# A change to a kernel

A Trainium2 kernel in raw Bass. Each change is traced through the code before it is run; then its result is given, and at the end why.

## The inputs

From the reference program:

~~~python
D_MODEL = 1024
BATCH = 1
SEQ = 1024
DEPTH = 1
EPS = 1e-6
SSD_EXPAND = 2
SSD_D_INNER = SSD_EXPAND * D_MODEL
SSD_HEAD_DIM = 64
SSD_N_HEADS = SSD_D_INNER // SSD_HEAD_DIM
SSD_N_GROUPS = 4
SSD_D_STATE = 128
SSD_GN = SSD_N_GROUPS * SSD_D_STATE
SSD_CONV_DIM = SSD_D_INNER + 2 * SSD_GN
SSD_CONV_WIDTH = 5
SSD_CHUNK = 128
DT_MIN = 0.001
DT_MAX = 0.1
ATTN_N_HEADS = 16
ATTN_N_KV_HEADS = 4
ATTN_HEAD_DIM = 64
ATTN_Q_DIM = ATTN_N_HEADS * ATTN_HEAD_DIM
ATTN_KV_DIM = ATTN_N_KV_HEADS * ATTN_HEAD_DIM
ATTN_WINDOW = 128
ATTN_BLOCK = 128
D_FF = -(-8 * D_MODEL // (3 * 256)) * 256
IN_SIZES = (SSD_D_INNER, SSD_CONV_DIM, SSD_N_HEADS, SSD_N_HEADS,
            ATTN_Q_DIM, ATTN_KV_DIM, ATTN_KV_DIM, D_MODEL, D_MODEL)
IN_PROJ_DIM = sum(IN_SIZES)
kernel_name = 'hybrid_ssd_swa_gated_encoder'
_drawn_inputs = setup_inputs
def setup_inputs(seed: int = 0) -> dict:
    key = jax.random.key(seed)
    ks = jax.random.split(key, 20)
    f32 = jnp.float32
    nrm = lambda k, shape, s: jax.random.normal(k, shape, f32) * s
    gain = lambda k, n: 1.0 + 0.05 * jax.random.normal(k, (DEPTH, n), f32)
    def dt_bias(k):
        u = jax.random.uniform(k, (DEPTH, SSD_N_HEADS), f32)
        dt = jnp.exp(u * (np.log(DT_MAX) - np.log(DT_MIN)) + np.log(DT_MIN))
        return dt + jnp.log(-jnp.expm1(-dt))
    def a_log(k):
        return jnp.log(jax.random.uniform(k, (DEPTH, SSD_N_HEADS), f32, 1.0, 16.0))
    return {
        'x': jax.random.normal(ks[0], (BATCH, SEQ, D_MODEL), f32),
        'pre_mix_norm': gain(ks[1], D_MODEL),
        'w_in': nrm(ks[2], (DEPTH, D_MODEL, IN_PROJ_DIM), D_MODEL ** -0.5),
        'conv_w': nrm(ks[3], (DEPTH, SSD_CONV_WIDTH, SSD_CONV_DIM), SSD_CONV_WIDTH ** -0.5),
        'conv_b': nrm(ks[4], (DEPTH, SSD_CONV_DIM), 0.02),
        'dt_bias_f': dt_bias(ks[5]),
        'dt_bias_b': dt_bias(ks[6]),
        'A_log_f': a_log(ks[7]),
        'A_log_b': a_log(ks[8]),
        'D_skip': 1.0 + 0.1 * jax.random.normal(ks[9], (DEPTH, SSD_N_HEADS), f32),
        'ssd_norm': gain(ks[10], SSD_D_INNER),
        'w_ssd_proj': nrm(ks[11], (DEPTH, SSD_D_INNER, D_MODEL), SSD_D_INNER ** -0.5),
        'attn_sink': nrm(ks[12], (DEPTH, ATTN_N_HEADS), 0.5),
        'w_attn_proj': nrm(ks[13], (DEPTH, ATTN_Q_DIM, D_MODEL), ATTN_Q_DIM ** -0.5),
        'w_out': nrm(ks[14], (DEPTH, D_MODEL, D_MODEL), D_MODEL ** -0.5),
        'post_mix_norm': gain(ks[15], D_MODEL),
        'pre_ffn_norm': gain(ks[16], D_MODEL),
        'w_ffn_in': nrm(ks[17], (DEPTH, D_MODEL, 2 * D_FF), D_MODEL ** -0.5),
        'w_ffn_out': nrm(ks[18], (DEPTH, D_FF, D_MODEL), D_FF ** -0.5),
        'post_ffn_norm': gain(ks[19], D_MODEL),
    }
def setup_inputs(seed=0):
    import zlib
    import numpy as np
    out = dict(_drawn_inputs(seed))
    spreads = {}
    factors = {'attn_sink': 5.284}
    for name, (base, spread) in spreads.items():
        noise = np.random.default_rng([zlib.crc32(name.encode()), seed]).standard_normal(out[name].shape)
        drawn = base * np.exp(spread * noise) if base else spread * noise
        out[name] = __import__('jax').numpy.asarray(drawn.astype(out[name].dtype))
    for name, factor in factors.items():
        out[name] = (out[name] * factor).astype(out[name].dtype)
    return out
~~~

## The kernel

This version passes the check below. Parts that the changes do not touch are left out, as marked.

~~~python
from contextlib import ExitStack
import concourse.bass as bass
from concourse import mybir
ALU = mybir.AluOpType
ACT = mybir.ActivationFunctionType
F32 = mybir.dt.float32
F32R = mybir.dt.float32r
AX_X = mybir.AxisListType.X
ds = bass.ds
P = 128
EPS = 1e-6
HEAD = 64
STATE = 128
CHUNK = 128
# ... lines 15 to 17 left out
def hybrid_encoder_layer(nc, x, pre_mix_norm, w_in, conv_w, conv_b, dt_bias_f, dt_bias_b, A_log_f, A_log_b,
                         D_skip, ssd_norm, w_ssd_proj, attn_sink, w_attn_proj, w_out, post_mix_norm,
                         pre_ffn_norm, w_ffn_in, w_ffn_out, post_ffn_norm, out):
    _, L, D = x.shape
    KT = D // P
    NT = L // CHUNK
    taps, conv_dim = conv_w.shape[1:]
    pad = taps // 2
    inner = w_ssd_proj.shape[1]
    H = D_skip.shape[1]
# ... lines 28 to 30 left out
    NI = inner // P
# ... lines 32 to 36 left out
    F = w_ffn_out.shape[1]
    FT = F // P
    FK = [KT] + 2 * [(FT - KT) // 2]
    FK0 = [0, KT, KT + (FT - KT) // 2]
    HALF = 512
    SCALE = HEAD ** -0.5
    c_z, c_xbc = 0, inner
    c_dt = c_xbc + conv_dim
    c_q = c_dt + 2 * H
    c_k = c_q + q_dim
# ... lines 47 to 53 stand in the diff
    for name, n, per in stages:
        U0[name], O0[name], NU[name] = u, o, n
# ... lines 56 to 63 stand in the diff
    w_ssd = w_ssd_proj[0].rearrange("(j k p) n -> p j k n", p=P, k=KT)
    w_mix = w_out[0].rearrange("(k p) n -> p k n", p=P)
    w_f1 = w_ffn_in[0].rearrange("(k p) n -> p k n", p=P)
    w_f2 = w_ffn_out[0].rearrange("(k p) n -> p k n", p=P)
    w_at = w_attn_proj[0].rearrange("(g r i p) n -> r g p i n", g=KV // 2, r=2, i=QR)
    x_rows = x[0].rearrange("(t p) d -> t p d", p=P)
    out_rows = out[0].rearrange("(t p) d -> t p d", p=P)
# ... lines 71 to 77 left out
    proj_d = dram("proj_d", [P, KT, L])
    ffn_d = dram("ffn_d", [P, KT, L])
    x1_d = dram("x1_d", [NT, P, D])
    cum_d = dram("cum_d", [G, NT, 2, R, CHUNK])
    top = [16512]
    def at(name, shape, off, dt=F32):
        return nc.alloc_sbuf_tensor_at(name, shape, dt, offset=off)
# ... lines 85 to 91 left out
    ident = const("ident", [P, P])
# ... lines 93 to 97 left out
    norm_a = const("norm_a", [P, D])
    norm_off = top[0]
    norm_b = const("norm_b", [P, D])
# ... lines 101 to 107 left out
    stat = const("stat", [P, 2, 8])
# ... lines 109 to 115 left out
    late = top[0]
# ... lines 117 to 120 left out
    base = top[0]
    K = 1024
    act_hi = at("act_hi", [P, KT, L], base, F32R)
    act_lo = at("act_lo", [P, KT, L], base + 32 * K, F32R)
# ... lines 125 to 175 left out
    y_sq = [at(f"y_sq{j}", [P, L], base + (144 + 4 * j) * K) for j in range(2)]
    y_lo = at("y_lo", [P, NI, L], base, F32R)
    y_hi = at("y_hi", [P, NI, L], base + 64 * K, F32R)
    yscale = at("yscale", [P, L], late)
# ... lines 180 to 199 stand in the diff
            sems[name] = nc.alloc_semaphore(name)
        return sems[name]
    def wait(eng, name, value):
        if not (isinstance(value, int) and value <= 0):
            eng.wait_ge(S(name), value)
    def pairs(eng, n, step, first=0, peel=False):
        if peel:
            step(0, 0)
            step(1, 1)
            first = 2
        turns = (n - first) // 2
        if turns > 0:
            with eng.Fori(0, turns) as i:
                for j in range(2):
                    step(i * 2 + (first + j), (first + j) % 2)
        for t in range(first + 2 * max(turns, 0), n):
            step(t, t % 2)
# ... lines 217 to 222 left out
    def skewed(eng, n, parts, lead=0):
        depth = max(lag for _, lag in parts)
        lead = max(lead, depth + depth % 2)
        for s in range(lead):
            for part, lag in parts:
                if 0 <= s - lag < n:
                    part(s - lag, (s - lag) % 2)
        with eng.Fori(0, (n - lead) // 2) as i:
            for j in range(2):
                for part, lag in parts:
                    part(i * 2 + (lead + j - lag), (lead + j - lag) % 2)
        for s in range(n, n + depth):
            for part, lag in parts:
                if s - lag < n:
                    part(s - lag, (s - lag) % 2)
# ... lines 238 to 246 left out
    with block:
        @block.sync
        def _(sp):
# ... lines 250 to 253 left out
            def w_plain(src, first):
                def load(v, p, t):
                    slot_free(v, p)
                    sp.dma_start(wraw[p][:, 0:KT, :], src[:, :, ds(t * P + first, P)]).then_inc(landed(p), 64)
                return load
# ... lines 259 to 273 left out
            def w_ffn_part(v, p, t, j):
                slot_free(v, p)
                sp.dma_start(wraw[p][:, 0:FK[j], :], w_f2[:, FK0[j]:FK0[j] + FK[j], ds(t * P, P)]).then_inc(landed(p), 64)
# ... lines 277 to 320 left out
            with sp.Fori(0, NT) as b:
                for j in range(KV):
                    src = w_plain(w1, (c_z if j < 2 else c_gate) + (j % 2) * P)
# ... lines 324 to 370 left out
            for j in range(2):
                wait(sp, f"y_stored{j}", 16 + 8 * G * NT)
                wait(sp, f"stored{j}", ST["attn end"])
# ... lines 374 to 379 left out
            def merge_load(t):
                wait(sp, "merge_out", t)
# ... lines 382 to 384 left out
            with sp.Fori(1, KT) as t:
                for j in range(2):
                    w_ssd_half(t * 2 + (U0["ssd"] + j), (U0["ssd"] + j) % 2, t, j)
# ... lines 388 to 428 stand in the diff
            pool.sem_inc(S("c_read_pool"), 2)
            pool.sem_inc(S("seg_b_done"), 1)
            pool.sem_inc(S("xdt_done"), 4)
# ... lines 432 to 434 left out
            def step(ins):
                step.n += 1
                ins.then_inc(S("const_step"), 1)
# ... lines 438 to 440 left out
            gp.memset(ident[:], 0.0).then_inc(S("const_step"), 1)
# ... lines 442 to 472 left out
            def store(dst, buf, done, n0=0):
                def s(t, p):
                    pool.wait_ge(S(done), t + (n0 + 1))
                    pool.dma_start(dst(t), buf[p][:]).then_inc(S(f"stored{p}"), 16)
                return s
# ... lines 478 to 504 left out
            with pool.Fori(0, G) as g:
                def back(i, p):
# ... lines 507 to 510 left out
                    gp.tensor_tensor(h_tmp[:], h_back[:, ds(c + 1, 1), :].rearrange("p c (r e) -> p (c r) e", e=HEAD),
                                     wide(heads(dec, 1, c, g), HEAD), ALU.mult).then_inc(S("h_decayed"), 1)
                pairs(pool, NT, back)
                def fwd_a(c, p):
# ... lines 515 to 521 left out
                    gp.tensor_tensor(cdec[p][:, 1, :, :], cdec[p][:, 1, :, :], cin[p][:].unsqueeze(1).to_broadcast((P, R, CHUNK)),
                                     ALU.mult).then_inc(S("c_read_pool"), 1)
                    pool.wait_ge(S("xtok_done"), n + 2)
                    for d in range(2):
                        gp.tensor_tensor(xdt[p][:, d, :, :], xtok[p][:], wide(heads(dtok, d, c, g), HEAD), ALU.mult
                                         ).then_inc(S("xdt_done"), 1)
                    gp.tensor_tensor(xend[p][:], xtok[p][:], wide(heads(wend, 0, c, g), HEAD), ALU.mult
                                     ).then_inc(S("xdt_done"), 1)
                pairs(pool, NT, fwd_a)
                for j in range(2):
# ... lines 532 to 551 stand in the diff
            def w_hi(v, p, kt=KT):
                act.wait_ge(S(f"w_landed{p}"), (v - p) * 32 + 64)
                wait(act, "mm_done", v - 1)
                sc.copy(whi[p][:, 0:kt, :], wraw[p][:, 0:kt, :]).then_inc(S("w_hi_done"), 1)
            def ahead(name, work, n=None, first=0):
# ... lines 557 to 561 left out
            def unit_done(name, t, per=1):
                act.wait_ge(S("mm_done"), t * per + (U0[name] + per))
            def out_ps(name, p):
                return pair_of(O0[name] + p)
# ... lines 566 to 568 left out
            def sq_x(t, p):
                act.wait_ge(S(f"tile_landed{p}"), (t - p) * 8 + 16)
                sc.activation(junk[:], x_t[p][:], ACT.Square, accum_out=stat[:, p, 0:1]).then_inc(S("n_squared"), 1)
                act.wait_ge(S("n_mean"), t + 1)
                sc.activation(stat[:, p, 2:3], stat[:, p, 1:2], ACT.Sqrt).then_inc(S("n_root"), 1)
# ... lines 574 to 578 left out
            HH = 2 * H
            w_hi(1, 1)
            act.wait_ge(S("small_landed"), 16 * (4 + taps + 2 + 2 + 1))
            act.wait_ge(S("mm_done"), 1)
# ... lines 583 to 589 left out
            sc.copy(dtok[:], ps[:, 4, :].rearrange("p (c d h) -> p d c h", c=NT, d=2)).then_inc(S("dt_tok"), 1)
            sc.copy(atok[:].rearrange("p c d h -> p (c d h)"), ps[:, 5, :]).then_inc(S("dt_tok"), 1)
# ... lines 592 to 607 left out
                sc.copy(praw[p][:, pad:pad + L], out_ps("xbc", p).rearrange("p a l -> p (a l)")).then_inc(S("moved"), 1)
# ... lines 609 to 645 left out
            def exps(b, j):
                q = j % 2
                act.wait_ge(S("max_done"), b * KV + (j + 1))
                for r in range(QR):
                    sc.activation(prob[q][:, r, :], prob[q][:, r, :], ACT.Exp, bias=soft[:, q, 2, r:r + 1], scale=SCALE,
                                  accum_out=soft[:, q, 3, r:r + 1]).then_inc(S("exp_done"), 1)
# ... lines 652 to 685 left out
            with act.Fori(0, G) as g:
# ... lines 687 to 695 left out
                def fwd_exp(c, p):
# ... lines 697 to 704 left out
                    sc.copy(xtok[p][:].rearrange("p r e -> p (r e)"), ps[:, 0, :]).then_inc(S("xtok_done"), 1)
                    act.wait_ge(S("fwd_state"), n + 1)
                    sc.copy(btok[p][:], ps[:, 1, 0:STATE]).then_inc(S("fwd_btok"), 1)
# ... lines 708 to 725 left out
            def y_hi_step(t, q):
# ... lines 727 to 730 left out
                sc.activation(y_sq[q % 2][:], y_raw[q][:], ACT.Square).then_inc(S("y_squared"), 1)
            fours(act, NI, y_hi_step)
            act.wait_ge(S("sq_mean"), 1)
            sc.activation(yscale[:], yscale[:], ACT.Sqrt).then_inc(S("y_root"), 1)
# ... lines 735 to 767 stand in the diff
                act.wait_ge(S("h2_turned"), t + 1)
# ... lines 769 to 775 stand in the diff
                sc.activation(gact[:], pair_of(O0["ffn_in"]).rearrange("p a l -> p (a l)"), ACT.Silu).then_inc(S("g_done"), 1)
            w_hi(U0["ffn_in"] + 1, (U0["ffn_in"] + 1) % 2)
            with act.Fori(0, FT - 1) as t:
                f_step(t)
                w_hi(t * 2 + (U0["ffn_in"] + 2), U0["ffn_in"] % 2)
                w_hi(t * 2 + (U0["ffn_in"] + 3), (U0["ffn_in"] + 1) % 2)
# ... lines 782 to 784 left out
            act.wait_ge(S("mm_done"), U0["ffn_out"])
            act.wait_ge(S("gact_read"), FT + 1)
            for half in range(2):
# ... lines 788 to 791 left out
                if half == 0:
                    split_f(f_hi, 0, FT)
                else:
                    act.wait_ge(S("mm_done"), U0["ffn_out"] + 3 * KT)
                    split_f(f_hi, KT, FT)
# ... lines 797 to 803 stand in the diff
                    ffn_hi(t, p, 2)
                    if not last:
                        ffn_hi(t, p, 3)
                    ffn_work(t, p)
                    if not last:
                        ffn_hi(t, p, 4)
                if half == 0:
                    for t in range(2):
                        ffn_step(t, t)
# ... lines 813 to 822 stand in the diff
            dve.sem_inc(S("c_read_dve"), 2)
            dve.sem_inc(S("y_gated"), 2)
            for name in ("seg_f_done", "o_moved", "attn_gated", "gact_read", "h_fwd_done", "back_x", "gm_done",
                         "h_back_done", "h2_lo_done"):
                dve.sem_inc(S(name), 1)
            def w_low(v, p, kt=KT):
                dve.wait_ge(S("w_hi_done"), v + 1)
                ve.tensor_tensor(wlo[p][:, 0:kt, :], wraw[p][:, 0:kt, :], whi[p][:, 0:kt, :].bitcast(F32), ALU.subtract
                                 ).then_inc(S("w_lo_done"), 1)
# ... lines 832 to 837 left out
            def out_ps(name, p):
                return pair_of(O0[name] + p)
            w_low(0, 0)
            dve.wait_ge(S("norm_landed"), 16)
            def mean(dst, src, done):
                ve.tensor_scalar(dst, src, 1.0 / D, EPS, ALU.mult, ALU.add).then_inc(S(done), 1)
            def x_norm(t, p):
                dve.wait_ge(S("n_squared"), t + 1)
                mean(stat[:, p, 1:2], stat[:, p, 0:1], "n_mean")
                dve.wait_ge(S("n_root"), t + 1)
                ve.reciprocal(stat[:, p, 3:4], stat[:, p, 2:3]).then_inc(S("n_rstd"), 1)
# ... lines 849 to 852 left out
            def h_low(t, p):
                dve.wait_ge(S("h_hi_done"), t + 1)
                cols = ds(t * CHUNK, CHUNK)
                ve.tensor_tensor(act_lo[:, :, cols], ps[:, 2 * p:2 * p + 2, :].rearrange("p a (b l) -> p (a b) l", l=CHUNK),
                                 act_hi[:, :, cols].bitcast(F32), ALU.subtract).then_inc(S("h_done"), 1)
            skewed(dve, NT, [(x_norm, 0), (h_low, 1)])
            HH = 2 * H
# ... lines 860 to 998 left out
            with dve.Fori(0, G) as g:
# ... lines 1000 to 1039 left out
                def fwd_b(c, p):
# ... lines 1041 to 1054 left out
                    ve.tensor_tensor(h_fwd[1 - p][:].rearrange("p r e -> p (r e)"), ps[:, 3, :],
                                     h_tmp[:].rearrange("p r e -> p (r e)"), ALU.add).then_inc(S("h_fwd_done"), 1)
# ... lines 1057 to 1067 left out
            dve.wait_ge(S("stored0"), ST["attn end"])
            dve.wait_ge(S("stored1"), ST["attn end"])
            def y_low_step(t, q):
                dve.wait_ge(S("y_hi_done"), t + 1)
                ve.scalar_tensor_tensor(y_lo[:, ds(t, 1), :].rearrange("p t l -> p (t l)"), y_raw[q][:], ncol[:, ds(t, 1)],
                                        y_hi[:, ds(t, 1), :].rearrange("p t l -> p (t l)").bitcast(F32),
                                        ALU.mult, ALU.subtract).then_inc(S("y_lo_done"), 1)
            fours(dve, NI, y_low_step)
            dve.wait_ge(S("sq_summed"), NI)
# ... lines 1077 to 1081 left out
            def merge_out(t, p):
                dve.wait_ge(S("mm_done"), t * 2 + (U0["ssd"] + 2))
                dve.wait_ge(S("merge_landed"), t * 32 + 32)
                mout = merged[:, ds(t, 1), :].rearrange("p t l -> p (t l)")
                ve.tensor_tensor(mout, out_ps("ssd", p).rearrange("p a l -> p (a l)"), yscale[:], ALU.mult
                                 ).then_inc(S("merge_step"), 1)
                dve.wait_ge(S("merge_step"), t * 2 + 1)
                ve.tensor_tensor(mout, mout, mga[:], ALU.mult).then_inc(S("merge_step"), 1)
                dve.wait_ge(S("merge_step"), t * 2 + 2)
                ve.tensor_tensor(mout, mout, mat[:], ALU.add).then_inc(S("merge_out"), 1)
            def merge_step(t, p):
                w_low(t * 2 + (U0["ssd"] + 2), U0["ssd"] % 2)
                merge_out(t, p)
                w_low(t * 2 + (U0["ssd"] + 3), (U0["ssd"] + 1) % 2)
# ... lines 1096 to 1109 stand in the diff
                    dve.wait_ge(S("n_root"), t + (n0 + NT + 1))
                    ve.reciprocal(stat[:, p, 3:4], stat[:, p, 2:3]).then_inc(S("n_rstd"), 1)
# ... lines 1112 to 1142 stand in the diff
                ve.tensor_tensor(f_act[:, ds(t, 1), :].rearrange("p t l -> p (t l)"),
                                 pair_of(O0["ffn_in"] + 1).rearrange("p a l -> p (a l)"), gact[:], ALU.mult
                                 ).then_inc(S("gact_read"), 1)
            w_low(U0["ffn_in"] + 1, (U0["ffn_in"] + 1) % 2)
            with dve.Fori(0, FT - 1) as t:
                w_low(t * 2 + (U0["ffn_in"] + 2), U0["ffn_in"] % 2)
# ... lines 1149 to 1153 left out
            for half in range(2):
                def low_f(hi, k0, k1, half=half):
                    cols = slice(half * HALF, (half + 1) * HALF)
                    with dve.Fori(k0, k1) as k:
                        dve.wait_ge(S("f_hi_done"), k + (half * FT + 1))
                        ve.tensor_tensor(f_lo[:, ds(k, 1), cols], f_act[:, ds(k, 1), cols], hi[:, ds(k, 1), :].bitcast(F32),
                                         ALU.subtract).then_inc(S("f_lo_done"), 1)
# ... lines 1161 to 1164 left out
                def ffn_low(t, p, half=half, last=False):
                    for j in ((2,) if last else (2, 3, 4)):
                        w_low(t * 3 + (U0["ffn_out"] + 3 * KT * half + j), (U0["ffn_out"] + p + j) % 2, FK[j % 3])
                if half == 0:
                    for t in range(2):
                        ffn_low(t, t)
# ... lines 1171 to 1181 stand in the diff
            for name in ("p_turned", "pv_done"):
                pe.sem_inc(S(name), 1)
            for name in ("x_read", "back_state", "fwd_state", "y_done"):
                pe.sem_inc(S(name), 2)
            def product(dst, p, ks, moving, first=True, last=True, ready=None, kt=KT):
                for k in ks:
                    if ready:
                        ready(k)
                    begin, end = first and k == 0, last and k == kt - 1
                    ins = None
                    for h, d in enumerate(dst):
                        mh, ml = moving(h, k)
                        te.matmul(d, whi[p][:, k, :], mh, start=begin, stop=False)
                        te.matmul(d, whi[p][:, k, :], ml, start=False, stop=False)
                    for h, d in enumerate(dst):
                        ins = te.matmul(d, wlo[p][:, k, :], moving(h, k)[0], start=False, stop=end)
                return ins
            def from_act(h, k):
                cols = slice(h * HALF, (h + 1) * HALF)
                return act_hi[:, k, cols], act_lo[:, k, cols]
            def from_h2(h, k):
                cols = slice(h * HALF, (h + 1) * HALF)
                return h2_hi[:, k, cols], h2_lo[:, k, cols]
            def unit(name, t, p, ready=None, moving=from_act):
                u0, o0 = U0[name], O0[name]
                b = 2 * ((o0 + p) % 2)
                pe.wait_ge(S("w_lo_done"), t + (u0 + 1))
                product([ps[:, b, :], ps[:, b + 1, :]], (u0 + p) % 2, range(KT), moving, ready=ready).then_inc(S("mm_done"), 1)
            pe.wait_ge(S("const_step"), 8)
            def turn_x(t, p):
                pe.wait_ge(S("xn_done"), t + 1)
                wait(pe, "h_done", t - 1)
                for k in range(KT):
                    ins = te.transpose(ps[:, 2 * p + k // 4, (k % 4) * P:(k % 4 + 1) * P], x_n[p][:, k * P:(k + 1) * P], ident[:])
                ins.then_inc(S("x_turned"), 1)
# ... lines 1217 to 1225 left out
            HH = 2 * H
            for src, bank in ((dt_v, 4), (dt_e, 5)):
                for c in range(NT):
                    ins = te.transpose(ps[:, bank, c * HH:(c + 1) * HH], src[0:HH, c * CHUNK:(c + 1) * CHUNK], ident[0:HH, 0:HH])
            ins.then_inc(S("dt_turned"), 1)
            pe.wait_ge(S("dt_tok"), 2)
            for d in range(2):
                for bank, mat_ in ((6, tri[:, d, :]), (7, ones[:])):
                    ins = te.matmul(ps[:, bank, d * NT * H:(d + 1) * NT * H].rearrange("p (c h) -> p c h", h=H), mat_,
# ... lines 1235 to 1237 left out
            for c in range(NT):
                ins = te.matmul(ps[0:HH, 4 + c // 2, (c % 2) * 256:(c % 2 + 1) * 256], atok[:, c, :, :].rearrange("p d h -> p (d h)"),
# ... lines 1240 to 1249 left out
            for t in range(NT):
                wait(pe, "v_turned", t - 1)
                for j in range(2):
                    ins = te.transpose(ps[:, 4 + t % 2, j * P:(j + 1) * P], stage[j][:, t * CHUNK:(t + 1) * CHUNK], ident[:])
                ins.then_inc(S("v_turn"), 1)
            pairs(pe, q_dim // P, q_unit)
            def score(b, j, heads):
# ... lines 1257 to 1259 left out
                for r in heads:
                    i = g * QR + r
                    dst = ps[:, 2 + r % 2, 0:3 * CHUNK]
# ... lines 1263 to 1320 left out
            with pe.Fori(0, G) as g:
# ... lines 1322 to 1350 left out
                def skip_x(c, p):
# ... lines 1352 to 1354 left out
                    for k in range(XT):
                        ins = te.matmul(ps[:, 4 + p, k * CHUNK:(k + 1) * CHUNK], ddiag[:, k, :], xin[p][:, k, :],
# ... lines 1357 to 1365 left out
                def sums(c, p):
# ... lines 1367 to 1372 left out
                    for r in range(R):
                        dst = ps[(r % 2) * HEAD:(r % 2 + 1) * HEAD, 4 + p, (r // 2) * CHUNK:(r // 2 + 1) * CHUNK]
                        for a, (lhs, rhs) in enumerate(((h_fwd[p][:, r, :], cdec[p][:, 0, r, :]),
# ... lines 1376 to 1378 left out
                            ins = te.matmul(dst, lhs, rhs, start=False, stop=a == 3, skip_group_check=True)
                    ins.then_inc(S("y_done"), 1)
                skewed_flat(NT, [(state, 1), (turn_fwd, 0), (attn_beside(1), 0), (sums, 1), (skip_x, 0)])
            def from_y(j):
                def moving(h, k):
                    cols = slice(h * HALF, (h + 1) * HALF)
                    return y_hi[:, j * KT + k, cols], y_lo[:, j * KT + k, cols]
                return moving
            def ssd_out(t, p, ready=None):
                u0 = U0["ssd"]
                b = 2 * ((O0["ssd"] + p) % 2)
                for j in range(2):
                    pe.wait_ge(S("w_lo_done"), t * 2 + (u0 + j + 1))
                    if j == 0:
                        wait(pe, "merge_out", t - 1)
                    product([ps[:, b, :], ps[:, b + 1, :]], (u0 + j) % 2, range(KT), from_y(j), first=j == 0, last=j == 1,
                            ready=(lambda k, j=j: ready(j * KT + k)) if ready else None).then_inc(S("mm_done"), 1)
            pe.wait_ge(S("y_gated"), G * NT + 2)
            def y_ready(k):
                pe.wait_ge(S("y_squared"), k + 1)
                for h in range(2):
                    ins = te.matmul(ps[:, 4 + h, :], ones[:], y_sq[k % 2][:, h * HALF:(h + 1) * HALF], start=k == 0,
                                    stop=k == NI - 1)
                ins.then_inc(S("sq_summed"), 1)
                pe.wait_ge(S("y_lo_done"), k + 1)
# ... lines 1404 to 1432 stand in the diff
                wait(pe, "g_done", t + 1)
                unit("ffn_in", t * 2, 0, moving=from_h2)
                wait(pe, "gact_read", t + 1)
                unit("ffn_in", t * 2 + 1, 1, moving=from_h2)
            with pe.Fori(0, FT) as t:
# ... lines 1438 to 1444 stand in the diff
                        wait(pe, "ffn_out_done", t + (half * KT - 1))
                    def moving(h, k, j=j):
                        hi = f_hi2 if half and j == 0 else f_hi
                        return hi[:, FK0[j] + k, :], f_lo[:, FK0[j] + k, half * HALF:(half + 1) * HALF]
# ... lines 1449 to 1460 stand in the diff
def kernel(**inputs):
    import numpy as _np
    import concourse.bacc as _bacc
# ... lines 1464 to 1475 left out
~~~

## The check

Each version is built for the chip and then run in the instruction-level simulator with its race detector on. The run must end, and the outputs must be finite and agree with the reference within bounds. A version can fail by a data race, a semaphore race, a deadlock, NaN or inf, wrong values, a read of memory that it has not written, or a refusal by the build. The simulator fills memory that was never written with NaN and refuses most reads of bytes that still belong to an earlier tile.

## Change 1, to the kernel above

~~~diff
--- before.py
+++ after.py
@@ -47,7 +47,7 @@
     c_v = c_k + kv_dim
     c_gate = c_v + kv_dim
     stages = [("dt", 1, 1), ("xbc", conv_dim // P, 1), ("kv", 2 * kv_dim // P, 1), ("q", q_dim // P, 1),
-              ("zg", NI + 2 * KT, 1), ("attn", KT, 1), ("ssd", 2 * KT, 2), ("mix", KT, 1), ("ffn_in", 2 * FT, 1),
+              ("zg", NI + 2 * KT, 1), ("attn", KT, 1), ("ssd", 2 * KT, 2), ("mix", 2 * KT, 1), ("ffn_in", 2 * FT, 1),
               ("ffn_out", 6 * KT, 3)]
     U0, O0, NU = {}, {}, {}
     u = o = 0
@@ -56,8 +56,8 @@
         u, o = u + n, o + n // per
     ALL_UNITS = u
     ST, n = {}, 0
-    for name, tiles in (("xbc", conv_dim // P), ("attn", KT), ("proj", KT), ("x1", NT),
-                        ("ffn", 2 * KT), ("out", NT)):
+    for name, tiles in (("xbc", conv_dim // P), ("attn", KT), ("proj", 2 * KT),
+                        ("ffn", 2 * KT)):
         ST[name], n = n, n + 8 * tiles
         ST[name + " end"] = n
     w1 = w_in[0].rearrange("(k p) n -> p k n", p=P)
@@ -180,20 +180,41 @@
     mga = at("mga", [P, L], norm_a_off)
     mat = at("mat", [P, L], norm_off)
     merged = at("merged", [P, KT, L], base + 128 * K)
-    pout = [at(f"pout{j}", [P, L], base + (72 + 4 * j) * K) for j in range(2)]
-    nf = [at(f"nf{j}", [P, KT, CHUNK], base + (96 + 4 * j) * K) for j in range(2)]
-    nx = [at(f"nx{j}", [P, D], base + (104 + 4 * j) * K) for j in range(2)]
-    n1 = [at(f"n1{j}", [P, D], base + (112 + 4 * j) * K) for j in range(2)]
-    n2 = [at(f"n2{j}", [P, D], base + (120 + 4 * j) * K) for j in range(2)]
-    nj = at("nj", [P, D], base + 128 * K)
+    m_hi = at("m_hi", [P, KT, L], late + 64 * K, F32R)
+    m_lo = at("m_lo", [P, KT, L], late + 96 * K, F32R)
+    pout = [at(f"pout{j}", [P, HALF], late + (164 + 2 * j) * K) for j in range(2)]
+    row = [P, 2, HALF]
+    n_bufs = [at(f"n_buf{j}", row, late + (128 + 4 * j) * K) for j in range(9)]
     h2_hi = at("h2_hi", [P, KT, L], late, F32R)
     h2_lo = at("h2_lo", [P, KT, L], late + 32 * K, F32R)
     f_act = at("f_act", [P, FT, L], late + 64 * K)
+    n_late = [f_act[:, 2 * j:2 * j + 2, 0:HALF] for j in range(9)]
     f_lo = at("f_lo", [P, FT, L], late + 64 * K, F32R)
     f_hi = at("f_hi", [P, FT, HALF], late, F32R)
     f_hi2 = at("f_hi2", [P, KT, HALF], late + 44 * K, F32R)
     fout = [at(f"fout{j}", [P, HALF], late + (60 + 2 * j) * K) for j in range(2)]
     ps = nc.alloc_psum_tensor("ps", [P, 8, 512], F32)
+    def norm_bufs(n0):
+        b = n_late if n0 else [x[:] for x in n_bufs]
+        return b[0:2], b[2:4], b[4:6], b[6:8], b[8]
+    def two(ap):
+        return ap.rearrange("p (a l) -> p a l", a=2)
+    def beside(norm_turn, turns, out):
+        out(0)
+        out(1)
+        for s in range(NT // 2):
+            norm_turn(s)
+            out(s + 2)
+        for t in range(NT // 2 + 2, KT):
+            out(t)
+        for s in range(NT // 2, turns):
+            norm_turn(s)
+    def norm_turns(parts):
+        def turn(s):
+            for part, lag in parts:
+                if 0 <= s - lag < NT:
+                    part(s - lag, (s - lag) % 2)
+        return turn
     sems = {}
     def S(name):
         if name not in sems:
@@ -388,41 +409,63 @@
                 merge_load(t)
             weights("mix", 0, 2)
             weights("mix", 2, KT)
+            def mix_weights(t):
+                v = U0["mix"] + KT + t
+                w_plain(w_mix, 0)(v, v % 2, t)
             def ffn_in_weights(v, p, t, j):
                 w_plain(w_f1, j * F)(v, p, t)
-            for j in range(2):
-                ffn_in_weights(U0["ffn_in"] + j, (U0["ffn_in"] + j) % 2, 0, j)
-            def norm_load(src, add, n0):
-                def load(t, p):
-                    wait(sp, "n_turned", t + (n0 - 1))
-                    sp.dma_start(nf[p][:], src[:, :, ds(t * CHUNK, CHUNK)]).then_inc(S(f"n_f_landed{p}"), 16)
-                    wait(sp, "n_added", t + (n0 - 1))
-                    if n0:
-                        wait(sp, "stored0", ST["x1 end"])
-                        wait(sp, "stored1", ST["x1 end"])
-                    sp.dma_start(nx[p][:], add[ds(t, 1), :, :].rearrange("t p d -> p (t d)")).then_inc(S(f"n_x_landed{p}"), 16)
-                return load
+            def norm_load(src, add, n0, t):
+                p = t % 2
+                nf, nx = norm_bufs(n0)[0:2]
+                wait(sp, "n_turned", t + (n0 - 1))
+                for a in range(2):
+                    sp.dma_start(nf[p][:, a, :].rearrange("p (k l) -> p k l", l=CHUNK),
+                                 src[:, a * KT // 2:(a + 1) * KT // 2, t * CHUNK:(t + 1) * CHUNK]
+                                 ).then_inc(S(f"n_f_landed{p}"), 16)
+                wait(sp, "n_added", t + (n0 - 1))
+                sp.dma_start(nx[p], two(add[t])).then_inc(S(f"n_x_landed{p}"), 16)
+            mix_weights(0)
+            mix_weights(1)
             wait(sp, "merge_out", KT)
             sp.dma_start(norm_a[:], post_mix_norm[0:1, :].to_broadcast((P, D))).then_inc(S("norm_landed"), 16)
             sp.dma_start(norm_b[:], pre_ffn_norm[0:1, :].to_broadcast((P, D))).then_inc(S("norm_landed"), 16)
-            wait(sp, "stored0", ST["proj end"])
-            wait(sp, "stored1", ST["proj end"])
-            pairs(sp, NT, norm_load(proj_d, x_rows, 0), peel=True)
+            for j in range(2):
+                wait(sp, f"stored{j}", ST["proj"] + 8 * KT)
+            for t in range(NT // 2):
+                norm_load(proj_d, x_rows, 0, t)
+                mix_weights(t + 2)
+            for t in range(NT // 2 + 2, KT):
+                mix_weights(t)
+            for j in range(2):
+                ffn_in_weights(U0["ffn_in"] + j, (U0["ffn_in"] + j) % 2, 0, j)
+            for j in range(2):
+                wait(sp, f"stored{j}", ST["proj end"])
+            for t in range(NT // 2, NT):
+                norm_load(proj_d, x_rows, 0, t)
             def ffn_pair(t, last):
                 for j in range(2):
                     ffn_in_weights(t * 2 + (U0["ffn_in"] + j), (U0["ffn_in"] + j) % 2, t, j)
             with sp.Fori(1, FT) as t:
                 ffn_pair(t, False)
-            for half in range(2):
-                def ffn_out_weights(t, p, half=half):
-                    for j in range(3):
-                        w_ffn_part(t * 3 + (U0["ffn_out"] + 3 * KT * half + j), (U0["ffn_out"] + p + j) % 2, t, j)
-                pairs(sp, KT, ffn_out_weights)
+            def ffn_out_weights(t, p, half=0):
+                for j in range(3):
+                    w_ffn_part(t * 3 + (U0["ffn_out"] + 3 * KT * half + j), (U0["ffn_out"] + p + j) % 2, t, j)
+            pairs(sp, KT, ffn_out_weights)
+            ffn_out_weights(0, 0, half=1)
+            ffn_out_weights(1, 1, half=1)
             sp.dma_start(norm_a[:], post_ffn_norm[0:1, :].to_broadcast((P, D))).then_inc(S("norm_landed"), 16)
-            wait(sp, "mm_done", ALL_UNITS)
-            wait(sp, "stored0", ST["ffn end"])
-            wait(sp, "stored1", ST["ffn end"])
-            pairs(sp, NT, norm_load(ffn_d, x1_d, NT))
+            for j in range(2):
+                wait(sp, f"stored{j}", ST["ffn"] + 8 * KT)
+                wait(sp, f"x1_stored{j}", 16 * NT // 2)
+            for t in range(NT // 2):
+                norm_load(ffn_d, x1_d, NT, t)
+                ffn_out_weights(t + 2, t % 2, half=1)
+            for t in range(NT // 2 + 2, KT):
+                ffn_out_weights(t, t % 2, half=1)
+            for j in range(2):
+                wait(sp, f"stored{j}", ST["ffn end"])
+            for t in range(NT // 2, NT):
+                norm_load(ffn_d, x1_d, NT, t)
         @block.gpsimd
         def _(pool):
             gp = nc.gpsimd
@@ -532,20 +575,25 @@
                     pool.wait_ge(S("attn_gated"), g * 2 + (j + 2))
                     pool.dma_start(attn_d[ds(g * 2 + j, 1), :, :].rearrange("t p l -> p (t l)"), gated[j][:]
                                    ).then_inc(S(f"stored{j}"), 16)
-            pairs(pool, KT, store(lambda t: proj_d[:, ds(t, 1), :].rearrange("p t l -> p (t l)"), pout, "proj_out"))
-            pairs(pool, NT, store(lambda t: x1_d[ds(t, 1), :, :].rearrange("t p d -> p (t d)"), n1, "n_added"))
-            for half in range(2):
-                def ffn_store(t, p, half=half):
-                    pool.wait_ge(S("ffn_out_done"), t + (half * KT + 1))
-                    pool.dma_start(ffn_d[:, ds(t, 1), half * HALF:(half + 1) * HALF].rearrange("p t l -> p (t l)"),
-                                   fout[p][:]).then_inc(S(f"stored{p}"), 16)
-                pairs(pool, KT, ffn_store)
-            def result(t, p):
-                pool.wait_ge(S("n_added"), t + (NT + 1))
-                pool.dma_start(out_rows[ds(t, 1), :, :].rearrange("t p d -> p (t d)"), n1[p][:]).then_inc(S(f"stored{p}"), 16)
-            pairs(pool, NT, result)
-            pool.wait_ge(S("stored0"), ST["out end"])
-            pool.wait_ge(S("stored1"), ST["out end"])
+            def proj_store(t, p, half=0):
+                pool.wait_ge(S("proj_out"), t + (half * KT + 1))
+                pool.dma_start(proj_d[:, ds(t, 1), half * HALF:(half + 1) * HALF].rearrange("p t l -> p (t l)"), pout[p][:]
+                               ).then_inc(S(f"stored{p}"), 16)
+            def row_store(dst, n0, name):
+                def s(t, p):
+                    pool.wait_ge(S("n_added"), t + (n0 + 1))
+                    pool.dma_start(two(dst[t]), norm_bufs(n0)[2][p]).then_inc(S(f"{name}_stored{p}"), 16)
+                return s
+            def ffn_store(t, p, half=0):
+                pool.wait_ge(S("ffn_out_done"), t + (half * KT + 1))
+                pool.dma_start(ffn_d[:, ds(t, 1), half * HALF:(half + 1) * HALF].rearrange("p t l -> p (t l)"),
+                               fout[p][:]).then_inc(S(f"stored{p}"), 16)
+            pairs(pool, KT, proj_store)
+            beside(norm_turns([(row_store(x1_d, 0, "x1"), 0)]), NT, lambda t: proj_store(t, t % 2, 1))
+            pairs(pool, KT, ffn_store)
+            beside(norm_turns([(row_store(out_rows, NT, "out"), 0)]), NT, lambda t: ffn_store(t, t % 2, 1))
+            pool.wait_ge(S("out_stored0"), 16 * NT // 2)
+            pool.wait_ge(S("out_stored1"), 16 * NT // 2)
         @block.scalar
         def _(act):
             sc = nc.scalar
@@ -735,33 +783,23 @@
             with act.Fori(0, KT) as t:
                 w_hi(t * 2 + (U0["ssd"] + 2), U0["ssd"] % 2)
                 w_hi(t * 2 + (U0["ssd"] + 3), (U0["ssd"] + 1) % 2)
-            def m_hi(t, p):
-                sc.copy(act_hi[:, ds(t, 1), :], merged[:, ds(t, 1), :]).then_inc(S("mix_hi_done"), 1)
             act.wait_ge(S("mm_done"), U0["mix"])
             act.wait_ge(S("merge_out"), KT)
-            pairs(act, KT, m_hi)
-            def p_work(t, p):
-                unit_done("mix", t)
-                wait(act, f"stored{p}", (t - p) * 8 + ST["proj"])
-                sc.copy(pout[p][:], out_ps("mix", p).rearrange("p a l -> p (a l)")).then_inc(S("proj_out"), 1)
-            def p_step(t, p):
-                w_hi(t + (U0["mix"] + 2), (p + U0["mix"]) % 2)
-                p_work(t, p)
-            pairs(act, KT - 1 - (KT - 1) % 2, p_step)
-            w_hi(KT - 2 + U0["mix"] + 2, (KT - 2 + U0["mix"]) % 2)
-            p_work(KT - 2, 0)
-            p_work(KT - 1, 1)
+            def split_m(t, p):
+                sc.copy(m_hi[:, ds(t, 1), :], merged[:, ds(t, 1), :]).then_inc(S("mix_hi_done"), 1)
+            pairs(act, KT, split_m)
             def n_a(n0):
                 def part(t, p):
                     act.wait_ge(S("n_turned"), t + (n0 + 1))
-                    sc.activation(nj[:], ps[:, 2 * p:2 * p + 2, :].rearrange("p a l -> p (a l)"), ACT.Square,
-                                  accum_out=stat[:, p, 0:1]).then_inc(S("n_squared"), 1)
+                    sc.activation(norm_bufs(n0)[4], ps[:, 2:4, :], ACT.Square, accum_out=stat[:, p, 0:1]
+                                  ).then_inc(S("n_squared"), 1)
                     act.wait_ge(S("n_mean"), t + (n0 + NT + 1))
                     sc.activation(stat[:, p, 2:3], stat[:, p, 1:2], ACT.Sqrt).then_inc(S("n_root"), 1)
                 return part
             def n_b(t, p):
                 act.wait_ge(S("n_added"), t + 1)
-                sc.activation(nj[:], n1[p][:], ACT.Square, accum_out=stat[:, p, 4:5]).then_inc(S("n2_squared_b"), 1)
+                sc.activation(norm_bufs(0)[4], norm_bufs(0)[2][p], ACT.Square, accum_out=stat[:, p, 4:5]
+                              ).then_inc(S("n2_squared_b"), 1)
                 act.wait_ge(S("n2_mean_b"), t + 1)
                 sc.activation(stat[:, p, 6:7], stat[:, p, 5:6], ACT.Sqrt).then_inc(S("n2_root_b"), 1)
             def n_c(t, p):
@@ -769,7 +807,15 @@
                 sc.copy(h2_hi[:, :, ds(t * CHUNK, CHUNK)],
                         ps[:, 4 + 2 * p:6 + 2 * p, :].rearrange("p a (b l) -> p (a b) l", l=CHUNK)
                         ).then_inc(S("h2_hi_done"), 1)
-            skewed(act, NT, [(n_c, 2), (n_b, 1), (n_a(0), 0)])
+            def p_step(t, p, half=0):
+                m = t + half * KT
+                if not (half and t == KT - 1):
+                    w_hi(m + (U0["mix"] + 2), (p + U0["mix"]) % 2)
+                act.wait_ge(S("mm_done"), m + (U0["mix"] + 1))
+                wait(act, f"stored{p}", (m - p) * 8 + ST["proj"])
+                sc.copy(pout[p][:], ps[:, (O0["mix"] + p) % 2, :]).then_inc(S("proj_out"), 1)
+            pairs(act, KT, p_step)
+            beside(norm_turns([(n_c, 2), (n_b, 1), (n_a(0), 0)]), NT + 2, lambda t: p_step(t, t % 2, 1))
             def f_step(t, last=False):
                 wait(act, "gact_read", t + 1)
                 act.wait_ge(S("mm_done"), t * 2 + (U0["ffn_in"] + 1))
@@ -797,7 +843,7 @@
                 def ffn_work(t, p, half=half):
                     act.wait_ge(S("mm_done"), t * 3 + (U0["ffn_out"] + 3 * KT * half + 3))
                     wait(act, f"stored{p}", (t - p) * 8 + (ST["ffn"] + 8 * KT * half))
-                    sc.copy(fout[p][:], ps[:, 2 * ((O0["ffn_out"] + p) % 2), :]).then_inc(S("ffn_out_done"), 1)
+                    sc.copy(fout[p][:], ps[:, (O0["ffn_out"] + p) % 2, :]).then_inc(S("ffn_out_done"), 1)
                 def ffn_hi(t, p, j, half=half):
                     w_hi(t * 3 + (U0["ffn_out"] + 3 * KT * half + j), (U0["ffn_out"] + p + j) % 2, FK[j % 3])
                 def ffn_step(t, p, last=False):
@@ -813,10 +859,7 @@
                     split_f(f_hi2, 0, KT, half=1)
                     pairs(act, KT, ffn_step, first=2)
                 else:
-                    pairs(act, KT - 2, ffn_step)
-                    ffn_step(KT - 2, 0)
-                    ffn_step(KT - 1, 1, last=True)
-            skewed(act, NT, [(n_a(NT), 0)])
+                    beside(norm_turns([(n_a(NT), 0)]), NT, lambda t: ffn_step(t, t % 2, last=t == KT - 1))
         @block.vector
         def _(dve):
             ve = nc.vector
@@ -1096,14 +1139,11 @@
             pairs(dve, KT, merge_step, peel=True)
             def m_low(t, p):
                 dve.wait_ge(S("mix_hi_done"), t + 1)
-                ve.tensor_tensor(act_lo[:, ds(t, 1), :], merged[:, ds(t, 1), :], act_hi[:, ds(t, 1), :].bitcast(F32), ALU.subtract
+                ve.tensor_tensor(m_lo[:, ds(t, 1), :], merged[:, ds(t, 1), :], m_hi[:, ds(t, 1), :].bitcast(F32), ALU.subtract
                                  ).then_inc(S("mix_lo_done"), 1)
             pairs(dve, KT, m_low)
-            with dve.Fori(0, (KT - 2) // 2) as i:
-                for j in range(2):
-                    w_low(i * 2 + (U0["mix"] + 2 + j), (U0["mix"] + j) % 2)
-            w_low(U0["ffn_in"], U0["ffn_in"] % 2)
             def n_a(n0):
+                nf, nx, n1, n2, _ = norm_bufs(n0)
                 def part(t, p):
                     dve.wait_ge(S("n_squared"), t + (n0 + NT + 1))
                     mean(stat[:, p, 1:2], stat[:, p, 0:1], "n_mean")
@@ -1112,31 +1152,35 @@
                     dve.wait_ge(S("n_rstd"), t + (n0 + NT + 1))
                     if n0 == 0:
                         wait(dve, "h2_turned", t - 1)
-                    ve.scalar_tensor_tensor(n2[p][:], ps[:, 2 * p:2 * p + 2, :].rearrange("p a l -> p (a l)"), stat[:, p, 3:4],
-                                            norm_a[:], ALU.mult, ALU.mult).then_inc(S("n_scaled"), 1)
+                    dve.wait_ge(S("norm_landed"), 64 if n0 else 48)
+                    ve.scalar_tensor_tensor(n2[p], ps[:, 2:4, :], stat[:, p, 3:4], two(norm_a[:]), ALU.mult, ALU.mult
+                                            ).then_inc(S("n_scaled"), 1)
                     dve.wait_ge(S("n_scaled"), t + (n0 + 1))
                     dve.wait_ge(S(f"n_x_landed{p}"), (t - p) * 8 + (8 * n0 + 16))
-                    name = "out" if n0 else "x1"
-                    wait(dve, f"stored{p}", (t - p) * 8 + ST[name])
-                    ve.tensor_tensor(n1[p][:], n2[p][:], nx[p][:], ALU.add).then_inc(S("n_added"), 1)
+                    wait(dve, f"{'out' if n0 else 'x1'}_stored{p}", (t - p) * 8)
+                    ve.tensor_tensor(n1[p], n2[p], nx[p], ALU.add).then_inc(S("n_added"), 1)
                 return part
             def n_b(t, p):
+                _, _, n1, n2, _ = norm_bufs(0)
                 dve.wait_ge(S("n2_squared_b"), t + 1)
                 mean(stat[:, p, 5:6], stat[:, p, 4:5], "n2_mean_b")
                 dve.wait_ge(S("n2_root_b"), t + 1)
                 ve.reciprocal(stat[:, p, 7:8], stat[:, p, 6:7]).then_inc(S("n2_rstd_b"), 1)
                 dve.wait_ge(S("n2_rstd_b"), t + 1)
-                ve.scalar_tensor_tensor(n2[p][:], n1[p][:], stat[:, p, 7:8], norm_b[:], ALU.mult, ALU.mult
+                ve.scalar_tensor_tensor(n2[p], n1[p], stat[:, p, 7:8], two(norm_b[:]), ALU.mult, ALU.mult
                                         ).then_inc(S("h2_done"), 1)
             def n_c(t, p):
                 dve.wait_ge(S("h2_hi_done"), t + 1)
                 cols = ds(t * CHUNK, CHUNK)
                 ve.tensor_tensor(h2_lo[:, :, cols], ps[:, 4 + 2 * p:6 + 2 * p, :].rearrange("p a (b l) -> p (a b) l", l=CHUNK),
                                  h2_hi[:, :, cols].bitcast(F32), ALU.subtract).then_inc(S("h2_lo_done"), 1)
-            dve.wait_ge(S("norm_landed"), 48)
-            skewed(dve, NT, [(n_c, 2), (n_b, 1), (n_a(0), 0)])
-            dve.wait_ge(S("stored0"), ST["x1 end"])
-            dve.wait_ge(S("stored1"), ST["x1 end"])
+            def mix_low(t, p, half=0):
+                if not (half and t == KT - 1):
+                    w_low(t + (half * KT + U0["mix"] + 2), (p + U0["mix"]) % 2)
+            pairs(dve, KT, mix_low)
+            beside(norm_turns([(n_c, 2), (n_b, 1), (n_a(0), 0)]), NT + 2, lambda t: mix_low(t, t % 2, 1))
+            dve.wait_ge(S("x1_stored0"), 16 * NT // 2)
+            dve.wait_ge(S("x1_stored1"), 16 * NT // 2)
             def f_step(t):
                 dve.wait_ge(S("g_done"), t + 2)
                 dve.wait_ge(S("mm_done"), t * 2 + (U0["ffn_in"] + 2))
@@ -1171,11 +1215,7 @@
                     low_f(f_hi2, 0, KT, half=1)
                     pairs(dve, KT, ffn_low, first=2)
                 else:
-                    pairs(dve, KT - 2, ffn_low)
-                    ffn_low(KT - 2, 0)
-                    ffn_low(KT - 1, 1, last=True)
-            dve.wait_ge(S("norm_landed"), 64)
-            skewed(dve, NT, [(n_a(NT), 0)])
+                    beside(norm_turns([(n_a(NT), 0)]), NT, lambda t: ffn_low(t, t % 2, last=t == KT - 1))
         @block.tensor
         def _(pe):
             te = nc.tensor
@@ -1404,29 +1444,36 @@
             ssd_out(0, 0, ready=y_ready)
             ssd_out(1, 1)
             pairs(pe, KT, ssd_out, first=2)
-            def mix_unit(t, p):
-                wait(pe, "proj_out", t - 1)
-                unit("mix", t, p, ready=(lambda k: pe.wait_ge(S("mix_lo_done"), k + 1)) if isinstance(t, int) and t == 0 else None)
-            pe.wait_ge(S("merge_out"), KT)
-            mix_unit(0, 0)
-            mix_unit(1, 1)
-            pairs(pe, KT, mix_unit, first=2)
+            def mix_out(t, p, half=0, ready=None):
+                m = t + half * KT
+                pe.wait_ge(S("w_lo_done"), m + (U0["mix"] + 1))
+                wait(pe, "proj_out", m - 1)
+                cols = slice(half * HALF, (half + 1) * HALF)
+                product([ps[:, (O0["mix"] + p) % 2, :]], (U0["mix"] + p) % 2, range(KT),
+                        lambda h, k: (m_hi[:, k, cols], m_lo[:, k, cols]), ready=ready).then_inc(S("mm_done"), 1)
             def turn_f(n0):
+                nf = norm_bufs(n0)[0]
                 def part(t, p):
-                    pe.wait_ge(S(f"n_f_landed{p}"), (t - p) * 8 + (8 * n0 + 16))
-                    wait(pe, "n_scaled", t + (n0 - 1))
+                    pe.wait_ge(S(f"n_f_landed{p}"), (t - p) * 16 + (16 * n0 + 32))
+                    wait(pe, "n_scaled", t + n0)
                     for k in range(KT):
-                        ins = te.transpose(ps[:, 2 * p + k // 4, (k % 4) * P:(k % 4 + 1) * P], nf[p][:, k, :], ident[:])
+                        a, b = k // (KT // 2), k % (KT // 2)
+                        ins = te.transpose(ps[:, 2 + a, b * P:(b + 1) * P], nf[p][:, a, b * P:(b + 1) * P], ident[:])
                     ins.then_inc(S("n_turned"), 1)
                 return part
             def turn_h2(t, p):
                 pe.wait_ge(S("h2_done"), t + 1)
                 wait(pe, "h2_lo_done", t)
                 for k in range(KT):
-                    ins = te.transpose(ps[:, 4 + 2 * p + k // 4, (k % 4) * P:(k % 4 + 1) * P], n2[p][:, k * P:(k + 1) * P], ident[:])
+                    a, b = k // (KT // 2), k % (KT // 2)
+                    ins = te.transpose(ps[:, 4 + 2 * p + a, b * P:(b + 1) * P], norm_bufs(0)[3][p][:, a, b * P:(b + 1) * P],
+                                       ident[:])
                 ins.then_inc(S("h2_turned"), 1)
-            pe.wait_ge(S("proj_out"), KT)
-            skewed(pe, NT, [(turn_f(0), 0), (turn_h2, 1)])
+            pe.wait_ge(S("merge_out"), KT)
+            mix_out(0, 0, ready=lambda k: pe.wait_ge(S("mix_lo_done"), k + 1))
+            mix_out(1, 1)
+            pairs(pe, KT, mix_out, first=2)
+            beside(norm_turns([(turn_h2, 1), (turn_f(0), 0)]), NT + 1, lambda t: mix_out(t, t % 2, 1))
             pe.wait_ge(S("h2_lo_done"), NT + 1)
             pe.wait_ge(S("n_scaled"), NT)
             def ffn_pair(t):
@@ -1438,7 +1485,7 @@
                 ffn_pair(t)
             def ffn_out(t, p, half, ready=None):
                 u0 = U0["ffn_out"] + half * 3 * KT
-                b = 2 * ((O0["ffn_out"] + p) % 2)
+                b = (O0["ffn_out"] + p) % 2
                 for j in range(3):
                     pe.wait_ge(S("w_lo_done"), t * 3 + (u0 + j + 1))
                     if j == 0:
@@ -1449,12 +1496,12 @@
                     product([ps[:, b, :]], (u0 + p + j) % 2, range(FK[j]), moving, first=j == 0, last=j == 2, kt=FK[j],
                             ready=(lambda k, j=j: ready(FK0[j] + k)) if ready else None).then_inc(S("mm_done"), 1)
             pe.wait_ge(S("gact_read"), FT + 1)
-            for half in range(2):
-                ffn_out(0, 0, half, ready=lambda k: pe.wait_ge(S("f_lo_done"), k + half * FT + 1))
-                ffn_out(1, 1, half)
-                pairs(pe, KT, lambda t, p: ffn_out(t, p, half), first=2)
-            pe.wait_ge(S("ffn_out_done"), 2 * KT)
-            skewed(pe, NT, [(turn_f(NT), 0)])
+            def f_ready(half):
+                return lambda k: pe.wait_ge(S("f_lo_done"), k + half * FT + 1)
+            ffn_out(0, 0, 0, ready=f_ready(0))
+            ffn_out(1, 1, 0)
+            pairs(pe, KT, lambda t, p: ffn_out(t, p, 0), first=2)
+            beside(norm_turns([(turn_f(NT), 0)]), NT, lambda t: ffn_out(t, t % 2, 1, ready=f_ready(1) if t == 0 else None))
 _INS = ['x', 'pre_mix_norm', 'w_in', 'conv_w', 'conv_b', 'dt_bias_f', 'dt_bias_b', 'A_log_f', 'A_log_b', 'D_skip',
         'ssd_norm', 'w_ssd_proj', 'attn_sink', 'w_attn_proj', 'w_out', 'post_mix_norm', 'pre_ffn_norm', 'w_ffn_in',
         'w_ffn_out', 'post_ffn_norm']
~~~

### Trace

1. Hunks in order.
- `stages`: mix becomes 16 units. `ST`: "proj" 16 tiles; "x1" and "out" removed.
- Buffers: `m_hi`, `m_lo`, nine `n_bufs`, half-width `pout`, `n_late` views of `f_act`; helpers `beside`, `norm_turns`.
- SP: second-half mix weights, and norm loads interleaved with weights.
- Pool: half stores; `x1_stored`, `out_stored`.
- Act, DVE: mix and FFN steps beside norm turns; FFN output in banks 0/1.
- PE: `mix_out` in banks 0/1, `turn_f` in 2/3, `turn_h2` in 4 to 7.

2. Numbers. KT=NT=8, FT=22, FK=[8,7,7]. U0: ssd 77, mix 93, ffn_in 109, ffn_out 153. O0: mix 85, ffn_in 101, ffn_out 145. ST: proj 256 to 384, ffn 384 to 512; each parity receives 16 per store, so 8 tiles give 64.

3. Do the weight units still run without gap or repeat? Act's ssd loop ends with `w_hi` 93 and 94. `p_step` half 0 takes m+95 = 95..102; half 1 takes 103..109, skipping the last; then `w_hi(U0["ffn_in"] + 1` takes 110. DVE's `mix_low` matches and is followed by `w_low` 110. SP loads 93..100, then `mix_weights` v=101..108, then 109, 110. Slot for v=95 is (0+93)%2=1, equal to v%2. The sequence is complete.

4. Banks. `mix_out` p=0 uses bank 1, p=1 bank 0. The ssd outputs there are read before `pe.wait_ge(S("merge_out"), KT)`. Reuse: `wait(pe, "proj_out", m - 1)`; m=2 needs the copy of m=0. ffn_in p=0 uses banks 2,3 behind `n_scaled` 8; p=1 uses banks 0,1. Are mix copies 14 and 15 finished then? Norm loads 4..7 follow `ST["proj end"]`, hence all 16 copies, and `n_scaled` 8 follows those loads. ffn_out then takes banks 1 and 0 after `gact_read` FT+1, which also covers the Silu read of 2,3.

5. Does `turn_f` overwrite banks 2,3 early, now that they are single buffered? It waits `n_scaled` >= t+n0. For t=1 that is 1, after DVE's scaling, which itself follows Act's square through `n_squared` and `n_rstd`. For n0=8, t=0 it is 8. The wait was tightened by one to suit. `turn_h2` keeps alternate pairs and `h2_lo_done` with its initial 1.

6. Load semaphores. `n_f_landed{p}` receives two DMAs, 32 per load; PE waits (t-p)*16+16*n0+32: t=0 gives 32, t=2 gives 64, n0=8 t=0 gives 160 after 128. The Trainium skill's DMA page warns that two in-flight DMAs on one semaphore can fill a partial count; here the wait is for the full sum, and load t+2 waits `n_turned` t+1, so no later load supplies it. `n_x_landed` gives 80 at n0=8, t=0, after 64.

7. Half columns of DRAM. Norm turns 0..3 read columns 0..511 after stored >= 320; m=8 cannot add to that count early, since Act's copy of m=8 waits stored 8*8+256=320. Turns 4..7 wait 384. FFN: 448, then 512. `x1_d` reads wait `x1_stored` 64 each. These close.

8. SBUF aliases. `m_hi`/`m_lo` occupy late+64K..128K, over y; Act waits `mm_done` 93, all ssd products complete. `merged` starts at base+128K, above `m_lo` because base >= late. `n_bufs` (late+128K..164K) and `pout` (to 168K) may overlap `merged`. First `pout` write waits `mm_done` 94; that unit's `ready` waited `mix_lo_done` up to 8, so both splits have read all of `merged`. The `nf` and `nx` loads come later still. h2 lies over y and `yscale`, dead by then.
`f_act` covers `n_bufs`: DVE waits `x1_stored0/1` 64, and f_step's `mm_done` follows `turn_h2` on PE. `n_late` uses columns 0:512 of `f_act` tiles 0..17, which alias the first half of `f_lo`; the loads wait all half-0 FFN stores, so those products are done. Half 1 reads columns 512 up only. This was the sharpest alias and the wait at ST["ffn"]+64 guards it.

9. Space. late+168K against base+160K: the constants between late and base and the earlier constants are left out, so no total can be formed. The limit needs late <= 57344 for a 224 KiB partition; visible constants do not exceed it.

10. Deadlock in mix `beside`. `slot_free` is left out; the trace takes it as requiring the previous user of a raw slot to be split. Half 0 finishes needing v up to 102, loaded before SP's stored wait. Act out(0), out(1) need 103, 104, which follow norm_load(0) and (1), neither with a positive wait. All engines then do turn 0. out(2) needs 105, behind norm_load(2), which waits `n_turned` 1 and `n_added` 1: turn 0 supplies both. out(3) needs 106, behind `n_added` 2: turn 1. Turn 1 internally: `n_added` 1, Act n_b(0), DVE h2_done 1, PE turn_h2(0) then turn_f(1), Act n_a(1); each engine's part order agrees. out(6) needs 109, issued before SP's proj end wait. Pool interleaves in the same order. Turns 4.. follow; PE runs 9 turns, Act and DVE 10, enough for lags 1 and 2.

11. FFN `beside`. Half 0's last step takes 24 and 25 relative, and SP loads 24..29 before its stored wait. Loads 28, 29 need splits 26, 27, made in out(0). out(1) takes 29, 30, 31; 30 follows norm_load(0), whose waits are satisfied. 34 needs split 32 from out(2), the same step that later consumes 34. norm_load(2) waits `n_added` 9 from turn 0; weights 36..38 after it serve out(3). Last step takes 47 only. No cycle.

12. Row buffers. n2[t] rewrite waits `h2_turned` t-1, so turn_h2(t-2) is done. n1 waits x1/out_stored (t-p)*8: t=2 needs 16, supplied by Pool's turn 0. `norm_a` is reloaded after ffn_in units, which follow `n_scaled` 8; DVE waits 64. `norm_b` sits over `mat` behind `merge_out` 8.

13. Operands. Square and scaling use [P,2,512] shapes throughout, `two(norm_a[:])` included; at most one PSUM input each. The accumulator sums along the free elements, so the split row still yields one sum of 1024. f32r halves stay written by copy and subtract.

14. Weighing. Nothing printed breaks. Riskiest access is the `n_late` load over `f_act`, closed by `wait(sp, f"stored{j}", ST["ffn"] + 8 * KT)`. Remaining doubt is the unseen space total and `slot_free`. The forecast is a pass.

Verdict before the run: it passes the check (chance of passing: 84 in 100).

### Result

The version passed the check.

## Why change 1 passed

A near version deadlocked:

~~~text
DeadlockException: Deadlock detected!
simulate(): machine quiescent with 5 timeline(s) still parked — deadlock:
  Core 0: DVE waits for SP, SP waits for DVE.
  The program has branches, so an instruction said to be still to come may never run.
  Core 0: DVE is stuck at I-4920 (EventSemaphore, just before kernel.py:873): norm_landed (Sem101) is 48 and must be >= 64. SP I-1044 (DMACopy, kernel.py:456) would add 16, but comes 2 instructions after I-1041, where SP is stuck.
[cut]
~~~

From that version to this one:

~~~diff
--- before.py
+++ after.py
@@ -1153,4 +1153,5 @@
                     if n0 == 0:
                         wait(dve, "h2_turned", t - 1)
+                    dve.wait_ge(S("norm_landed"), 64 if n0 else 48)
                     ve.scalar_tensor_tensor(n2[p], ps[:, 2:4, :], stat[:, p, 3:4], two(norm_a[:]), ALU.mult, ALU.mult
                                             ).then_inc(S("n_scaled"), 1)
@@ -1178,5 +1179,4 @@
                     w_low(t + (half * KT + U0["mix"] + 2), (p + U0["mix"]) % 2)
             pairs(dve, KT, mix_low)
-            dve.wait_ge(S("norm_landed"), 48)
             beside(norm_turns([(n_c, 2), (n_b, 1), (n_a(0), 0)]), NT + 2, lambda t: mix_low(t, t % 2, 1))
             dve.wait_ge(S("x1_stored0"), 16 * NT // 2)
@@ -1216,5 +1216,4 @@
                     pairs(dve, KT, ffn_low, first=2)
                 else:
-                    dve.wait_ge(S("norm_landed"), 64)
                     beside(norm_turns([(n_a(NT), 0)]), NT, lambda t: ffn_low(t, t % 2, last=t == KT - 1))
         @block.tensor
~~~

The easiest place to break is where DVE waits for the reloaded `norm_a`. SP issues `ffn_out_weights(0, 0, half=1)` and `ffn_out_weights(1, 1, half=1)` before that DMA. Counted from the start of ffn_out, these are units 24 to 29. DVE's last half-0 `ffn_low` splits 23, 24 and 25. Units 28 and 29 reuse the slots of 26 and 27, which DVE splits only in half 1's `out(0)`, so SP's reload depends on that step.

The near version put `dve.wait_ge(S("norm_landed"), 64)` in front of the whole `beside`, so before `out(0)`. The message shows the cycle: DVE holds at 48 of 64, and SP's DMACopy that would add 16 lies behind the point where SP is stuck. The stuck wait is likely the slot wait for 28 or 29; the body of `slot_free` is left out.

The passing version has `dve.wait_ge(S("norm_landed"), 64 if n0 else 48)` inside `n_a`, just before the read of `norm_a`. `beside` calls `out(0)` and `out(1)` first, so 26 and 27 are split before the wait, SP loads 28 and 29 and reaches the reload (30 and 31 are loaded only after it), and the wait is met. The rule comes from the code and the message: a wait must not precede, on its queue, work that its producer needs.

On a chip. No chip run of this version is shown, and a pass in the simulator leaves that open.

The trace in hindsight. The forecast was right. Step 11 decided it: "Loads 28, 29 need splits 26, 27, made in out(0)". Step 12 notes only "DVE waits 64" and never ties that wait's place, after `out(0)`, to SP's reload behind 28 and 29, so the real risk was half closed.

False in step 8: "`f_act` covers `n_bufs`". `f_act` ends at late+152K and `n_bufs` at late+164K, so it covers six of the nine. False in step 11: "weights 36..38 after it serve out(3)". `out(3)` takes 35, 36, 37; 38 goes to `out(4)`.

Steps 10 and 11 rest on the unseen `slot_free`, and step 9 on unseen constants. The pass settles the space doubt for the build and the absence of a cycle in this run.

To carry over. When a loop is interleaved with work that frees load slots, check for each wait on a later load from that queue that the waiting engine first does the splits that the queue's earlier loads need.
